# A change to a kernel

A Trainium2 kernel in raw Bass. Each change is traced through the code before it is run; then its result is given, and at the end why.

## The inputs

From the reference program:

~~~python
D_MODEL = 1024
BATCH = 1
SEQ = 512
DEPTH = 2
EPS = 1e-6
MLSTM_HEADS = 4
MLSTM_HEAD_DIM = 128
MLSTM_WIDTH = MLSTM_HEADS * MLSTM_HEAD_DIM
MLSTM_CHUNK = 128
CONV_GROUPS = 4
CONV_CH = D_MODEL // 2
CONV_K = 3
IN0_WIDTH = 4 * MLSTM_WIDTH + 2 * MLSTM_HEADS + 3 * CONV_CH
MIX0_WIDTH = MLSTM_WIDTH + CONV_CH
SB_HEADS = 16
SB_HEAD_DIM = D_MODEL // SB_HEADS
SB_BLOCK = 128
PEER_HEADS = 8
PEER_NKEYS = 128
PEER_EXPERTS = PEER_NKEYS * PEER_NKEYS
PEER_QDIM = 256
PEER_HALF = PEER_QDIM // 2
PEER_TOPK = 16
PEER_TOKEN_BLOCK = 128
kernel_name = "hybrid_mlstm_conv_stickbreak_peer"
_drawn_inputs = setup_inputs
def setup_inputs(seed: int = 0) -> dict:
    key = jax.random.key(seed)
    ks = iter(jax.random.split(key, 40))
    nrm = lambda shape, s: jax.random.normal(next(ks), shape, jnp.float32) * s
    gain = lambda n: 1.0 + 0.02 * jax.random.normal(next(ks), (n,), jnp.float32)
    D = D_MODEL
    inp = {}
    inp["x"] = nrm((BATCH, SEQ, D), 1.0)
    inp["c"] = nrm((BATCH, D), 1.0)
    inp["l0_ada_w"] = nrm((D, 6 * D), 0.2 * D ** -0.5)
    inp["l0_ada_b"] = nrm((6 * D,), 0.01)
    inp["l0_norm_mix"] = gain(D)
    inp["l0_w_in"] = nrm((D, IN0_WIDTH), D ** -0.5)
    inp["l0_b_igate"] = nrm((MLSTM_HEADS,), 0.5)
    inp["l0_b_fgate"] = jnp.linspace(3.0, 6.0, MLSTM_HEADS, dtype=jnp.float32) + nrm((MLSTM_HEADS,), 0.1)
    inp["l0_conv_w"] = nrm((CONV_K, CONV_CH), CONV_K ** -0.5)
    inp["l0_mlstm_norm"] = gain(MLSTM_WIDTH)
    inp["l0_w_out"] = nrm((MIX0_WIDTH, D), MIX0_WIDTH ** -0.5)
    inp["l0_norm_ffn"] = gain(D)
    inp["l0_peer_wq"] = nrm((D, PEER_HEADS * PEER_QDIM), D ** -0.5)
    inp["l0_peer_k1"] = nrm((PEER_NKEYS, PEER_HALF), PEER_HALF ** -0.5)
    inp["l0_peer_k2"] = nrm((PEER_NKEYS, PEER_HALF), PEER_HALF ** -0.5)
    inp["l0_peer_u"] = nrm((PEER_EXPERTS, D), D ** -0.5)
    inp["l0_peer_v"] = nrm((PEER_EXPERTS, D), PEER_HEADS ** -0.5)
    inp["l1_ada_w"] = nrm((D, 6 * D), 0.2 * D ** -0.5)
    inp["l1_ada_b"] = nrm((6 * D,), 0.01)
    inp["l1_norm_mix"] = gain(D)
    inp["l1_w_qkv"] = nrm((D, 3 * D), D ** -0.5)
    inp["l1_q_norm"] = gain(SB_HEAD_DIM)
    inp["l1_k_norm"] = gain(SB_HEAD_DIM)
    inp["l1_w_out"] = nrm((D, D), D ** -0.5)
    inp["l1_norm_ffn"] = gain(D)
    inp["l1_peer_wq"] = nrm((D, PEER_HEADS * PEER_QDIM), D ** -0.5)
    inp["l1_peer_k1"] = nrm((PEER_NKEYS, PEER_HALF), PEER_HALF ** -0.5)
    inp["l1_peer_k2"] = nrm((PEER_NKEYS, PEER_HALF), PEER_HALF ** -0.5)
    inp["l1_peer_u"] = nrm((PEER_EXPERTS, D), D ** -0.5)
    inp["l1_peer_v"] = nrm((PEER_EXPERTS, D), PEER_HEADS ** -0.5)
    return inp
def setup_inputs(seed=0):
    import zlib
    import numpy as np
    out = dict(_drawn_inputs(seed))
    spreads = {}
    factors = {'l0_b_igate': 43.312,
     'l0_mlstm_norm': 2.868,
     'l1_ada_b': 2.75,
     'l1_norm_mix': 3.281,
     'l1_q_norm': 6.577,
     'l1_k_norm': 6.454,
     'l1_norm_ffn': 10.156}
    for name, (base, spread) in spreads.items():
        noise = np.random.default_rng([zlib.crc32(name.encode()), seed]).standard_normal(out[name].shape)
        drawn = base * np.exp(spread * noise) if base else spread * noise
        out[name] = __import__('jax').numpy.asarray(drawn.astype(out[name].dtype))
    for name, factor in factors.items():
        out[name] = (out[name] * factor).astype(out[name].dtype)
    return out
~~~

## The kernel

This version passes the check below. Parts that the changes do not touch are left out, as marked.

~~~python
from contextlib import ExitStack
import concourse.bass as bass
from concourse import mybir
F32 = mybir.dt.float32
F32R = mybir.dt.float32r
BF16 = mybir.dt.bfloat16
U32 = mybir.dt.uint32
ALU = mybir.AluOpType
ACT = mybir.ActivationFunctionType
AX_X = mybir.AxisListType.X
ds = bass.ds
P = 128
SEQ = 512
D = 1024
DC = D // P
EPS = 1e-6
CH = SEQ // P
HEADS = 4
SB_HEADS = 16
HD = D // SB_HEADS
PH = 8
TOPK = 16
# ... lines 23 to 29 stand in the diff
MASKED = -1.0e30
NO_SIGN = 0x7FFFFFFF
N_IN = 29
N_OUT = DC
N_WQ = 2 * PH
N_DENSE = 2 * NKEYS
# ... lines 36 to 39 left out
DENSE0 = WQ0 + N_WQ
# ... lines 41 to 43 left out
DENSE1 = WQ1 + N_WQ
N_TILES = DENSE1 + N_DENSE
WQ = (WQ0, WQ1)
DENSE = (DENSE0, DENSE1)
OUTP = (OUT0, OUT1)
RING = 4
# ... lines 50 to 56 stand in the diff
assert len(EVAC) == N_TILES
def emptied(kind, t):
    return EVAC[:t + 1].count(kind)
def build(nc, stream, x_t, c, ada, ada_b, gains, gate_b, conv_w, mnorm, keys, qk_norm, out_t):
    ctx = ExitStack()
    base = -(-nc.sbuf_base // 64) * 64
    limit = nc.sbuf_usable_end
    place = [base]
    def sb(name, shape, dt=F32):
        size = mybir.dt.size(dt)
        for n in shape[1:]:
            size *= n
        t = nc.alloc_sbuf_tensor_at(name, shape, dt, offset=place[0])
        place[0] += -(-size // 64) * 64
        assert place[0] <= limit, (name, place[0], limit)
        return t
# ... lines 73 to 75 left out
    halfones = sb("halfones", [P, P])
    negtri = sb("negtri", [P, P])
    negones = sb("negones", [P, P])
    masked = sb("masked", [P, P], BF16)
# ... lines 80 to 85 stand in the diff
    scol = sb("scol", [P, 4, DC])
    g1p = sb("g1p", [P, 4, DC])
    gateb = sb("gateb", [HEADS, 2])
# ... lines 89 to 91 left out
    keysT = sb("keysT", [P, 2, 2, NKEYS])
    cvec = sb("cvec", [P, D])
    adacol = sb("adacol", [P, 2])
    grant = sb("grant", [P, 1])
    ada_w = sb("ada_w", [P, 2, D])
    raw = sb("raw", [P, RING, D])
    w_hi = sb("w_hi", [P, RING, D], F32R)
    w_lo = sb("w_lo", [P, RING, D], F32R)
    xT = sb("xT", [P, DC, SEQ])
    h_hi = sb("h_hi", [P, DC, SEQ], F32R)
    h_lo = sb("h_lo", [P, DC, SEQ], F32R)
    arena = place[0]
    KB = 1024
    ada_first = sb("ada_first", [P, 2 * DC, D])
    place[0] = arena + 64 * KB
    sq = sb("sq", [P, 2, SEQ])
    acc = sb("acc", [P, SEQ])
    rstd = sb("rstd", [P, SEQ])
    hw = sb("hw", [P, 2, SEQ])
    place[0] = arena
    qT = sb("qT", [P, HEADS, SEQ])
    kT = sb("kT", [P, HEADS, SEQ])
    vT = sb("vT", [P, HEADS, SEQ])
    oT = sb("oT", [P, HEADS, SEQ])
    rows_at = place[0]
    cbT = sb("cbT", [P, HEADS, SEQ])
    ccT = sb("ccT", [P, HEADS, SEQ])
    chT = sb("chT", [P, HEADS, SEQ])
# ... lines 120 to 127 left out
    hd = sb("hd", [P, 3, SEQ])
    place[0] = rows_at
# ... lines 130 to 136 left out
    assert place[0] <= rows_at + 3 * HEADS * SEQ * 4
    wrow = rrow
    place[0] = arena
    aq = sb("aq", [P, DC, SEQ])
    ak = sb("ak", [P, DC, SEQ])
    av = sb("av", [P, CH, D])
    work_at = place[0]
    qf = sb("qf", [P, 2, SEQ])
    qsq = sb("qsq", [P, 2, SEQ])
    qrs = sb("qrs", [P, SEQ])
    place[0] = work_at
# ... lines 148 to 181 stand in the diff
    def S(name):
        if name not in sems:
            sems[name] = ctx.enter_context(nc.semaphore(name))
        return sems[name]
    landed = [S(f"landed{i}") for i in range(RING)]
    split_hi, split_lo, tile_done = S("split_hi"), S("split_lo"), S("tile_done")
    emptied_sem = {"a": S("emptied_a"), "d": S("emptied_d")}
    def wait(eng, sem, value):
        if isinstance(value, int) and value <= 0:
            return
        eng.wait_ge(sem, value)
    def zbank(h, j):
        return (bank, misc)[h % 2][j]
    block = ctx.enter_context(nc.Block())
    @block.sync
    def _(sp_):
        def load(i, s):
            sp_.dma_start(raw[:, s, :], stream[ds(i * RING + s, 1), :, :].rearrange("a p n -> p (a n)")
                          ).then_inc(landed[s], 16)
        for s in range(RING):
            load(0, s)
        full = N_TILES // RING
        with sp_.Fori(1, full) as i:
            for s in range(RING):
                sp_.wait_ge(split_lo, i * RING + s - RING + 1)
                load(i, s)
        for t in range(full * RING, N_TILES):
            sp_.wait_ge(split_lo, t - RING + 1)
            load(full, t - full * RING)
        sp_.wait_ge(S("out_stored"), 16 * DC)
    @block.gpsimd
    def _(pool):
        def link(ins, n=[0]):
            n[0] += 1
            ins.then_inc(S("pool_link"), 1)
            pool.wait_ge(S("pool_link"), n[0])
# ... lines 218 to 221 left out
        for t in (ident, identb):
            pool.affine_select(out=t[:], in_=t[:], compare_op=ALU.not_equal, fill=1.0, base=0,
                               pattern=[[-1, P]], channel_multiplier=1)
        pool.affine_select(out=rowsel[:], in_=rowsel[:], compare_op=ALU.not_equal, fill=1.0, base=0,
                           pattern=[[-1, HEADS], [0, P]], channel_multiplier=1)
        for t in (negtri, masked):
            pool.affine_select(out=t[:], in_=t[:], compare_op=ALU.is_ge, fill=0.0, base=0,
                               pattern=[[-1, P]], channel_multiplier=1)
        pool.affine_select(out=causal[:], in_=causal[:], compare_op=ALU.is_ge, fill=0.0, base=0,
                           pattern=[[1, P]], channel_multiplier=-1)
        pool.affine_select(out=halfones[:, 0:HD], in_=halfones[:, 0:HD], compare_op=ALU.is_ge, fill=0.0,
                           base=HD - 1, pattern=[[0, HD]], channel_multiplier=-1)
# ... lines 234 to 239 stand in the diff
            pool.tensor_tensor(w_lo[:, s, :], raw[:, s, :], w_hi[:, s, :].bitcast(F32),
                               ALU.subtract).then_inc(split_lo, 1)
        full = N_TILES // RING
        with pool.Fori(0, full) as i:
            for s in range(RING):
                low(i, s)
        for t in range(full * RING, N_TILES):
            low(full, t - full * RING)
    @block.scalar
    def _(act):
        def high(t, off=0):
            if t >= N_TILES:
                return
            s = t % RING
            act.wait_ge(landed[s], 16 * (t // RING + 1) + off * (16 // RING))
            wait(act, tile_done, t - RING + 1 + off)
            act.activation(w_hi[:, s, :], raw[:, s, :], ACT.Copy).then_inc(split_hi, 1)
        def link(ins, n=[0]):
            n[0] += 1
            ins.then_inc(S("act_link"), 1)
            act.wait_ge(S("act_link"), n[0])
# ... lines 261 to 271 left out
        def ada_load(n, off=0):
            wait(act, S("ada_used"), n - 1 + off)
            src = ada[ds(2 * DC + n + off, 1), :, :].rearrange("a p n -> p (a n)")
            act.dma_start(ada_w[:, n % 2, :], src).then_inc(S(f"ada{n % 2}"), 16)
# ... lines 276 to 281 left out
        def norm(tag, x_ready, h_free):
            if x_ready:
                act.wait_ge(*x_ready)
            for k in range(DC):
                wait(act, S(tag + "_acc"), k - 1)
# ... lines 287 to 293 left out
        for m in range(N_IN):
# ... lines 295 to 299 left out
            act.wait_ge(tile_done, t + 1)
            b = bank[t % RING]
            e = emptied_sem["a"]
# ... lines 303 to 345 left out
        def projected_out(layer):
            for m in range(N_OUT):
                high(OUTP[layer] + m + LEAD)
        def peer(layer):
            L = str(layer)
# ... lines 351 to 358 stand in the diff
                high(t + LEAD)
                act.wait_ge(tile_done, t + 1)
                wait(act, S("scores" + L), m - 1)
                act.activation(qs[:, m % 2, :], bank[t % RING][:], ACT.Copy
                               ).then_inc(emptied_sem["a"], 1)
# ... lines 364 to 384 stand in the diff
                    act.activation(stage[:, s, :, 4 * (q % quads):4 * (q % quads) + 4],
                                   misc[q % 4][:].rearrange("p (t e) -> p e t", t=4),
                                   ACT.Copy).then_inc(S("g_out" + L), 1)
                    if q % quads == quads - 1:
                        act.wait_ge(S("g_out" + L), i * (2 * quads) + q + 5)
# ... lines 390 to 433 stand in the diff
        def root(m):
            act.wait_ge(S("qk_var"), m + 1)
            act.activation(qrs[:], qrs[:], ACT.Sqrt).then_inc(S("qk_std"), 1)
# ... lines 437 to 440 left out
        for m in range(N_QKV):
            t = QKV1 + m
            high(t + LEAD)
            act.wait_ge(tile_done, t + 1)
            if m < 2 * DC:
                wait(act, S("qk_done"), m - 1)
                act.activation(qsq[:, m % 2, :], bank[t % RING][:], ACT.Square)
                act.activation(qf[:, m % 2, :], bank[t % RING][:], ACT.Copy
                               ).then_inc(emptied_sem["a"], 1)
            else:
                if m < 2 * DC + 2:
                    act.wait_ge(S("qk_done"), m - 1)
                wait(act, S("av_tp"), m - 2 * DC - 1)
                act.activation(qf[:, m % 2, :], bank[t % RING][:], ACT.Copy
                               ).then_inc(emptied_sem["a"], 1)
# ... lines 456 to 467 left out
        def weights(h):
            for j in range(CH):
                act.wait_ge(S("logw"), CH * h + j + 1)
                wait(act, S("att_out"), h)
# ... lines 472 to 484 left out
        peer(1)
        for m in range(DC):
            act.wait_ge(emptied_sem["d"], emptied("d", N_TILES - 1) - DC + m + 1)
# ... lines 488 to 502 stand in the diff
                wh = w_hi[:, t % RING, k * P:(k + 1) * P]
                wl = w_lo[:, t % RING, k * P:(k + 1) * P]
                pe.matmul(b[:], wh, hi(k), start=(k == 0), stop=False)
# ... lines 506 to 512 stand in the diff
            pe.wait_ge(S(tag + "_acc"), DC)
            pe.matmul(misc[0][:], ones[:], acc[:], start=True, stop=True).then_inc(S(tag + "_sum"), 1)
        pe.wait_ge(S("const_ready"), 1)
        norm("n0")
        for m in range(N_IN):
            h_tile(IN0 + m, ready=(lambda k: pe.wait_ge(S("n0_lo"), k + 1)) if m == 0 else None)
# ... lines 519 to 532 left out
        for h in range(HEADS):
            wait(pe, S("hm"), h)
# ... lines 535 to 542 left out
            wait(pe, S("hm_var"), h)
# ... lines 544 to 546 left out
            pe.wait_ge(S("kw"), h + 1)
# ... lines 548 to 572 left out
                pe.wait_ge(S("mix_lo"), k + 1)
            else:
                pe.wait_ge(S("conv_lo"), k - HEADS + 1)
# ... lines 576 to 582 stand in the diff
                pe.wait_ge(emptied_sem["a"], emptied("a", WQ[layer] + m))
                wait(pe, S("sc" + L), m - 1)
                for k in range(CH):
                    last = pe.matmul(misc[m % 2][:, k * P:(k + 1) * P], qs[:, m % 2, k * P:(k + 1) * P],
                                     keysT[:, layer, m % 2, :], start=True, stop=True)
                last.then_inc(S("scores" + L), 1)
            for m in range(N_WQ):
                h_tile(WQ[layer] + m, ready=(lambda k: pe.wait_ge(S(f"f{L}_lo"), k + 1)) if m == 0 else None)
# ... lines 591 to 634 stand in the diff
            pe.wait_ge(emptied_sem["a"], emptied("a", QKV1 + m))
            wait(pe, S("qk_var"), m - 1)
            pe.matmul(misc[2 + m % 2][:], halfones[:], qsq[:, m % 2, :], start=True, stop=True
                      ).then_inc(S("qk_ss"), 1)
        def turn_v(k):
            pe.wait_ge(emptied_sem["a"], emptied("a", QKV1 + 2 * DC + k))
            wait(pe, S("av_out"), k - 1)
# ... lines 642 to 645 left out
        for m in range(N_QKV):
            h_tile(QKV1 + m, ready=(lambda k: pe.wait_ge(S("n1_lo"), k + 1)) if m == 0 else None)
# ... lines 648 to 694 left out
    def _(dve):
        links = [0]
        def link(ins):
            links[0] += 1
            ins.then_inc(S("dve_link"), 1)
            dve.wait_ge(S("dve_link"), links[0])
        def ada_dot(n, dst, off=0):
            s = n % 2
            dve.wait_ge(S(f"ada{s}"), 16 * (n // 2 + 1) + (off * 8))
            dve.tensor_tensor_reduce(ada_w[:, s, :], ada_w[:, s, :], cvec[:], 1.0, 0.0, ALU.mult, ALU.add,
                                     dst).then_inc(S("ada_used"), 1)
        def columns(n, l, part):
            dve.scalar_tensor_tensor(out=scol[:, n, :], in0=mod[:, l, part + DC:part + 2 * DC], scalar=1.0,
                                     in1=gain[:, n, :], op0=ALU.add, op1=ALU.mult)
        def norm(tag, n, l, part, h_free=None):
# ... lines 710 to 717 left out
            dve.tensor_scalar(rstd[:], misc[0][:], 1.0 / D, EPS, ALU.mult, ALU.add).then_inc(S(tag + "_var"), 1)
            dve.wait_ge(S(tag + "_std"), 1)
            link(dve.reciprocal(rstd[:], rstd[:]))
            def low(k):
                dve.wait_ge(S(tag + "_hi"), k + 1)
                dve.tensor_tensor(h_lo[:, k, :], hw[:, k % 2, :], h_hi[:, k, :].bitcast(F32),
                                  ALU.subtract).then_inc(S(tag + "_lo"), 1)
            for k in range(DC + 1):
                if k < DC:
                    wait(dve, S(tag + "_lo"), k - 1)
                    link(dve.tensor_tensor(hw[:, k % 2, :], xT[:, k, :], rstd[:], ALU.mult))
                    dve.tensor_scalar(hw[:, k % 2, :], hw[:, k % 2, :], scol[:, n, k:k + 1],
                                      mod[:, l, part + k:part + k + 1], ALU.mult, ALU.add
                                      ).then_inc(S(tag + "_h"), 1)
                if k:
                    low(k - 1)
# ... lines 734 to 740 stand in the diff
        dve.wait_ge(S("silu"), 1)
        for n in range(2 * DC):
            if n % 4 == 0:
                dve.wait_ge(S(f"ada_first{n // 4}"), 16)
            last = dve.tensor_tensor_reduce(ada_first[:, n, :], ada_first[:, n, :], cvec[:], 1.0, 0.0,
                                            ALU.mult, ALU.add, mod[:, 0, n:n + 1])
        link(last)
        dve.wait_ge(S("small_landed"), 16 * 7)
        link(dve.tensor_tensor(mod[:, 0, 0:2 * DC], mod[:, 0, 0:2 * DC], adab[:, 0, 0:2 * DC], ALU.add))
        columns(0, 0, 0)
        dve.wait_ge(S("x_landed"), 16)
        link(dve.tensor_scalar(qkn[:, 0:1], qkn[:, 0:1], float(HD) ** -0.5, None, ALU.mult))
        norm("n0", 0, 0, 0)
        for n in range(4 * DC):
            ada_dot(n, mod[:, 0, 2 * DC + n:2 * DC + n + 1])
        dve.wait_ge(S("ada_used"), 4 * DC)
        link(dve.tensor_tensor(mod[:, 0, 2 * DC:], mod[:, 0, 2 * DC:], adab[:, 0, 2 * DC:], ALU.add))
        dve.tensor_scalar(g1p[:, 0, :], mod[:, 0, 2 * DC:3 * DC], 1.0, None, ALU.add)
        dve.tensor_scalar(g1p[:, 1, :], mod[:, 0, 5 * DC:6 * DC], 1.0, None, ALU.add)
        columns(1, 0, 3 * DC)
        dve.wait_ge(emptied_sem["a"], N_IN)
        for k in range(HEADS):
            u, y = ccT[:, k, :], chT[:, k, :]
            link(dve.tensor_tensor(u, ccT[:, k, :], chT[:, k, :], ALU.mult))
            link(dve.tensor_scalar(y, u, convw[:, k, 2:3], None, ALU.mult))
            for n in (1, 2):
                link(dve.scalar_tensor_tensor(out=chT[:, k, n:], in0=ccT[:, k, 0:SEQ - n],
                                              scalar=convw[:, k, 2 - n:3 - n], in1=chT[:, k, n:],
                                              op0=ALU.mult, op1=ALU.add))
            dve.tensor_tensor(y, y, cbT[:, k, :], ALU.mult).then_inc(S("conv"), 1)
# ... lines 771 to 784 left out
        link(dve.scalar_tensor_tensor(out=scanb[:, 0, :, H:], in0=lf[:], scalar=0.0, in1=t1[:],
                                      op0=ALU.min, op1=ALU.subtract))
# ... lines 787 to 818 left out
        for h in range(HEADS):
# ... lines 820 to 823 left out
            last.then_inc(S("kw"), 1)
            dve.wait_ge(S("m_mm"), h + 1)
            wait(dve, S("mix_lo"), h)
# ... lines 827 to 830 left out
            dve.tensor_tensor(w1, qT[:, h, :], misc[2][:], ALU.mult).then_inc(S("qw"), 1)
# ... lines 832 to 843 left out
            dve.tensor_tensor(by_chunk(w0), by_chunk(w0), causal[:].unsqueeze(1).to_broadcast([P, CH, P]),
                              ALU.mult).then_inc(S("pt"), 1)
# ... lines 846 to 850 left out
            dve.tensor_tensor(w1, misc[2][:], w2, ALU.mult).then_inc(S("hm"), 1)
            dve.wait_ge(S("hm_ss"), h + 1)
            dve.tensor_scalar(w2, misc[3][:], 1.0 / P, EPS, ALU.mult, ALU.add).then_inc(S("hm_var"), 1)
            dve.wait_ge(S("hm_std"), h + 1)
            link(dve.reciprocal(w2, w2))
            link(dve.tensor_tensor(w1, w1, w2, ALU.mult))
            dve.scalar_tensor_tensor(out=w0, in0=w1, scalar=mnormc[:, h:h + 1], in1=oT[:, h, :],
                                     op0=ALU.mult, op1=ALU.mult).then_inc(S("mix"), 1)
            dve.wait_ge(S("mix_hi"), h + 1)
            dve.tensor_tensor(h_lo[:, h, :], w0, h_hi[:, h, :].bitcast(F32), ALU.subtract
                              ).then_inc(S("mix_lo"), 1)
        def output(layer):
            for m in range(N_OUT):
                x_update(OUTP[layer] + m, m, 2 * layer)
        def peer(layer):
            L = str(layer)
            norm("f" + L, 2 * layer + 1, layer, 3 * DC)
            def step(instructions):
                for ins in instructions:
                    last = ins()
                link(last)
            def top16(values, spare, v, i):
                r = range(CH)
                step([lambda c=c: dve.max(v(c)[:, 0:8], values(c)) for c in r])
                step([lambda c=c: dve.max_index(i(c)[:, 0:8], v(c)[:, 0:8], values(c)) for c in r] +
                     [lambda c=c: dve.match_replace(spare(c), v(c)[:, 0:8], values(c), LOWEST) for c in r])
                step([lambda c=c: dve.max(v(c)[:, 8:16], spare(c)) for c in r])
                return [lambda c=c: dve.max_index(i(c)[:, 8:16], v(c)[:, 8:16], spare(c)) for c in r]
# ... lines 879 to 885 stand in the diff
                dve.wait_ge(S("ranked" + L), m + 1)
            def choose(h):
                link(dve.tensor_tensor(
                    cand[:].rearrange("p c (a b) -> p c a b", a=TOPK),
                    v16[:, :, h, 0, :].unsqueeze(3).to_broadcast([P, CH, TOPK, TOPK]),
                    v16[:, :, h, 1, :].unsqueeze(2).to_broadcast([P, CH, TOPK, TOPK]), ALU.add))
                step(top16(lambda c: cand[:, c, :], lambda c: cand2[:, c, :],
                           lambda c: topv[:, c, h, :], lambda c: topi[:, c, h, :]))
            for m in range(N_WQ):
# ... lines 895 to 897 left out
            dve.tensor_tensor(ex[:, 2, :, :, :], topv[:], topv[:, :, :, 0:1].to_broadcast([P, CH, PH, TOPK]),
                              ALU.subtract).then_inc(S("gate_arg" + L), 1)
            dve.tensor_scalar(pos[:, 0], topi[:], 4, None, ALU.logical_shift_right)
            link(dve.tensor_scalar(pos[:, 1], topi[:], TOPK - 1, None, ALU.bitwise_and))
            dve.tensor_copy(posf[:], pos[:])
            link(dve.tensor_copy(i16f[:], i16[:]))
            for half in range(2):
                for c_ in range(CH):
                    where = posf[:, half, c_, :, :].unsqueeze(3).to_broadcast([P, PH, TOPK, TOPK])
                    index = i16f[:, c_, :, half, :].unsqueeze(2).to_broadcast([P, PH, TOPK, TOPK])
                    sixteen = iota[:, 0:TOPK].unsqueeze(1).unsqueeze(1).to_broadcast([P, PH, TOPK, TOPK])
                    link(dve.tensor_tensor(pick[:], where, sixteen, ALU.is_equal))
                    link(dve.tensor_tensor(pick[:], pick[:], index, ALU.mult))
                    last = dve.tensor_reduce(ex[:, half, c_, :, :], pick[:], AX_X, ALU.add)
# ... lines 912 to 914 left out
                dve.wait_ge(S("ex" + L), half + 1)
            dve.wait_ge(S("gate_exp" + L), 1)
            link(dve.tensor_reduce(red[:], ex[:, 2, :, :, :], AX_X, ALU.add))
            link(dve.reciprocal(red[:], red[:]))
            dve.tensor_tensor(ex[:, 2, :, :, :], ex[:, 2, :, :, :],
# ... lines 920 to 976 stand in the diff
        dve.tensor_scalar(g1p[:, 2, :], mod[:, 1, 2 * DC:3 * DC], 1.0, None, ALU.add)
        link(dve.tensor_scalar(g1p[:, 3, :], mod[:, 1, 5 * DC:6 * DC], 1.0, None, ALU.add))
        norm("n1", 2, 1, 0)
        for m in range(2 * DC):
            dve.wait_ge(S("qk_ss"), m + 1)
            dve.tensor_scalar(qrs[:], misc[2 + m % 2][:], 1.0 / HD, EPS, ALU.mult, ALU.add
# ... lines 983 to 986 left out
            dve.scalar_tensor_tensor(out=(aq, ak)[which][:, k, :], in0=qf[:, m % 2, :],
                                     scalar=qkn[:, which:which + 1], in1=qrs[:], op0=ALU.mult, op1=ALU.mult
                                     ).then_inc(S("qk_done"), 1)
            dve.wait_ge(S("qk_done"), m + 1)
        def sticks(h):
            if h >= 2:
                dve.wait_ge(S("logw"), CH * (h - 1))
            for j in range(CH):
                dve.wait_ge(S("z"), CH * h + j + 1)
                dve.tensor_scalar(sp[:, h % 2, j, j * P:].bitcast(U32), zbank(h, j)[:, j * P:].bitcast(U32),
# ... lines 997 to 1003 left out
        for h in range(SB_HEADS):
# ... lines 1005 to 1008 left out
            dve.tensor_tensor(h_lo[o:o + HD, h // 2, :], zbank(h, 0)[o:o + HD, :],
                              h_hi[o:o + HD, h // 2, :].bitcast(F32), ALU.subtract).then_inc(S("o_lo"), 1)
# ... lines 1011 to 1013 left out
def kernel(**inputs):
# ... lines 1015 to 1017 left out
    a = {k: np.asarray(v) for k, v in inputs.items()}
    def tiles(w):
        return w.reshape(DC, P, -1, P).transpose(2, 1, 0, 3).reshape(-1, P, D)
# ... lines 1021 to 1030 stand in the diff
    W = HEADS * P
    gate_tile = np.zeros((D, P), w_in.dtype)
    gate_tile[:, 0:HEADS] = w_in[:, 4 * W:4 * W + HEADS]
    gate_tile[:, 32:32 + HEADS] = w_in[:, 4 * W + HEADS:4 * W + 2 * HEADS]
# ... lines 1035 to 1039 left out
    data = {
        "stream": stream,
        "x_t": a["x"].reshape(SEQ, DC, P).transpose(2, 1, 0),
        "c": a["c"].reshape(D),
        "ada": np.concatenate([a[f"l{l}_ada_w"].T.reshape(ADA, P, D) for l in range(2)]),
# ... lines 1045 to 1047 left out
        "conv_w": a["l0_conv_w"].reshape(3, HEADS, P).transpose(2, 1, 0),
# ... lines 1049 to 1054 left out
    args = [nc.dram_tensor(k + "_dram", v.shape, F32, kind="ExternalInput").ap() for k, v in data.items()]
    out_t = nc.dram_tensor("out_dram", (P, DC, SEQ), F32, kind="ExternalOutput").ap()
    build(nc, *args, out_t)
    r = run(nc, [{k + "_dram": v for k, v in data.items()}], core_ids=[0])
    return r.results[0]["out_dram"].transpose(2, 1, 0).reshape(1, SEQ, D)
~~~

## The check

Each version is built for the chip and then run in the instruction-level simulator with its race detector on. The run must end, and the outputs must be finite and agree with the reference within bounds. A version can fail by a data race, a semaphore race, a deadlock, NaN or inf, wrong values, a read of memory that it has not written, or a refusal by the build. The simulator fills memory that was never written with NaN and refuses most reads of bytes that still belong to an earlier tile.

## Change 1, to the kernel above

~~~diff
--- before.py
+++ after.py
@@ -23,7 +23,9 @@
 NKEYS = 128
 GROUP = 8
 NGROUP = NKEYS // GROUP
-UNIT = 4
+V_TURNS = (NGROUP - 4) // 2
+UNIT = 2
+U_EARLY, U_GATES = 40, 64
 BATCH = 64
 NBATCH = SEQ // BATCH
 LOWEST = -3.0e38
@@ -50,7 +52,7 @@
 LEAD = 3
 ADA = 6 * DC
 def evacuators():
-    dense = "a" * GROUP + ("a" * GROUP + "d" * GROUP) * (NGROUP - 1) + "d" * GROUP
+    dense = "a" * NKEYS + "d" * NKEYS
     layer = "d" * N_OUT + "a" * N_WQ + dense
     return "a" * N_IN + layer + "a" * N_QKV + layer
 EVAC = evacuators()
@@ -80,6 +82,7 @@
     causal = sb("causal", [P, P])
     rowsel = sb("rowsel", [HEADS, HEADS, P])
     iota = sb("iota", [P, P])
+    iotab = sb("iotab", [P, P], BF16)
     mod = sb("mod", [P, 2, ADA])
     adab = sb("adab", [P, 2, ADA])
     gain = sb("gain", [P, 4, DC])
@@ -148,34 +151,42 @@
     sp = sb("sp", [P, 2, CH, SEQ])
     att = sb("att", [P, CH, SEQ])
     place[0] = arena
+    sc = sb("sc", [P, N_WQ, CH, NKEYS])
+    place[0] = arena
+    i16f = sb("i16f", [P, CH, PH, 2, TOPK])
+    pos = sb("pos", [P, 2, CH, PH, TOPK], U32)
+    posf = sb("posf", [P, 2, CH, PH, TOPK])
+    pick = sb("pick", [P, PH, TOPK, TOPK])
+    place[0] = arena + N_WQ * SEQ * 4
     qs = sb("qs", [P, 2, SEQ])
-    sc = sb("sc", [P, 2, CH, NKEYS])
     sc2 = sb("sc2", [P, CH, NKEYS])
     v16 = sb("v16", [P, CH, PH, 2, TOPK])
     i16 = sb("i16", [P, CH, PH, 2, TOPK], U32)
-    i16f = sb("i16f", [P, CH, PH, 2, TOPK])
     cand = sb("cand", [P, CH, TOPK * TOPK])
     cand2 = sb("cand2", [P, CH, TOPK * TOPK])
     topv = sb("topv", [P, CH, PH, TOPK])
     topi = sb("topi", [P, CH, PH, TOPK], U32)
-    pos = sb("pos", [P, 2, CH, PH, TOPK], U32)
-    posf = sb("posf", [P, 2, CH, PH, TOPK])
-    pick = sb("pick", [P, PH, TOPK, TOPK])
     ex = sb("ex", [P, 3, CH, PH, TOPK])
     red = sb("red", [P, CH, PH])
+    assert place[0] <= limit - 4 * SEQ * 4
     place[0] = arena
     stage = sb("stage", [P, 2, NKEYS, BATCH])
-    exT = sb("exT", [P, 3, SEQ])
-    one1 = sb("one1", [P, 2, 4, NKEYS])
-    one2 = sb("one2", [P, 2, 4, NKEYS])
+    exT = sb("exT", [P, 5, SEQ])
+    one1 = sb("one1", [P, 2, 4, NKEYS], BF16)
+    one2 = sb("one2", [P, 2, 4, 3, NKEYS], BF16)
+    part = one2[:].rearrange("p a b c d -> p (a b c d)")[:, 0:SEQ]
+    place[0] = limit - 4 * SEQ * 4 - (limit % 64)
+    assert place[0] >= arena + 64 * 1024 + 5 * SEQ * 4 + 8 * 1024 - 64
+    gel = sb("gel", [P, 4, SEQ])
     place[0] = arena
     a_hi = sb("a_hi", [P, 2, GROUP, SEQ], F32R)
     a_lo = sb("a_lo", [P, 2, GROUP, SEQ], F32R)
     gates = sb("gates", [P, 2, NBATCH, UNIT, BATCH])
-    gel = sb("gel", [P, 2, SEQ])
-    prod = sb("prod", [P, SEQ])
+    gin = sb("gin", [P, 2, UNIT, SEQ])
+    assert place[0] <= limit - 4 * SEQ * 4 - (limit % 64)
     g_dram = [nc.dram_tensor(f"g_dram{l}", (NBATCH, P, NKEYS, BATCH), F32, kind="Internal").ap()
               for l in range(2)]
+    gel_dram = [nc.dram_tensor(f"gel_dram{l}", (NKEYS, P, SEQ), F32, kind="Internal").ap() for l in range(2)]
     bank = [ctx.enter_context(nc.psum_tensor(f"bank{i}", [P, SEQ], F32)) for i in range(RING)]
     misc = [ctx.enter_context(nc.psum_tensor(f"misc{i}", [P, SEQ], F32)) for i in range(4)]
     sems = {}
@@ -234,6 +245,8 @@
         pool.affine_select(out=halfones[:, HD:], in_=halfones[:, HD:], compare_op=ALU.is_ge, fill=0.0,
                            base=-HD, pattern=[[0, HD]], channel_multiplier=1)
         pool.iota(iota[:], [[1, P]], base=0, channel_multiplier=0,
+                  allow_small_or_imprecise_dtypes=True)
+        pool.iota(iotab[:], [[1, P]], base=0, channel_multiplier=0,
                   allow_small_or_imprecise_dtypes=True).then_inc(S("const_ready"), 1)
         def low(i, s):
             pool.wait_ge(split_hi, i * RING + s + 1)
@@ -351,8 +364,7 @@
             norm("f" + L, (emptied_sem["d"], emptied("d", OUTP[layer] + N_OUT - 1)), None)
             def scores_out(m):
                 act.wait_ge(S("scores" + L), m + 1)
-                wait(act, S("ranked" + L), m - 1)
-                act.activation(sc[:, m % 2, :, :], misc[m % 2][:].rearrange("p (c n) -> p c n", c=CH),
+                act.activation(sc[:, m, :, :], misc[m % 2][:].rearrange("p (c n) -> p c n", c=CH),
                                ACT.Copy).then_inc(S("sc" + L), 1)
             for m in range(N_WQ):
                 t = WQ[layer] + m
@@ -364,21 +376,46 @@
                 if m:
                     scores_out(m - 1)
             scores_out(N_WQ - 1)
+            t0 = DENSE[layer]
+            stored = [S(f"gel_stored{L}{s}") for s in range(4)]
+            def u_tile(n, off=0):
+                t, s = t0 + n, n % 4
+                high(t + LEAD, off)
+                act.wait_ge(tile_done, t + 1 + off)
+                wait(act, stored[s], 16 * (n // 4) + off * 4)
+                act.activation(gel[:, s, :], bank[t % RING][:], ACT.Gelu).then_inc(emptied_sem["a"], 1)
+                act.wait_ge(emptied_sem["a"], emptied("a", t) + off)
+                act.dma_start(gel_dram[layer][ds(n + off, 1)].rearrange("a p t -> p (a t)"), gel[:, s, :]
+                              ).then_inc(stored[s], 16)
+            for n in range(4):
+                u_tile(n)
+            first = 24
+            with act.Fori(0, (first - 4) // 4) as i:
+                for n in range(4, 8):
+                    u_tile(n, i * 4)
+            for n in range(first, first + 4):
+                u_tile(n)
             act.wait_ge(S("gate_arg" + L), 1)
             act.activation(ex[:, 2, :, :], ex[:, 2, :, :], ACT.Exp).then_inc(S("gate_exp" + L), 1)
+            with act.Fori(0, (U_EARLY - first - 4) // 4) as i:
+                for n in range(first + 4, first + 8):
+                    u_tile(n, i * 4)
+            act.wait_ge(S("ex_tp" + L), 3)
             for n in range(3):
-                act.wait_ge(S("ex_tp" + L), n + 1)
                 act.activation(exT[:, n, :], misc[n][:], ACT.Copy).then_inc(S("exT" + L), 1)
             link(act.activation(grant[:], ones[:, 0:1], ACT.Copy))
             act.activation(grant[:], ones[:, 0:1], ACT.Copy).then_inc(S("g_out" + L), 4)
             for s in range(2):
                 act.wait_ge(S("g_out" + L), 4)
-                act.wait_ge(S(f"stored{L}0"), 16) if s else None
+                if s:
+                    act.wait_ge(S(f"stored{L}0"), 16)
                 act.activation(grant[:], ones[:, 0:1], ACT.Copy).then_inc(S(f"stored{L}{s}"), 16)
             quads = BATCH // 4
             with act.Fori(0, NBATCH // 2) as i:
                 for q in range(2 * quads):
                     s = q // quads
+                    if q % 2 == 0:
+                        u_tile(U_EARLY + q // 2, i * quads)
                     act.wait_ge(S("g_mm" + L), i * (2 * quads) + q + 3)
                     if q % quads == 0:
                         act.wait_ge(S(f"stored{L}{s}"), i * 16 + 16)
@@ -390,44 +427,40 @@
                         act.dma_start(g_dram[layer][ds(i * 2 + s, 1)].rearrange("a p e t -> p (a e t)"),
                                       stage[:, s, :, :].rearrange("p e t -> p (e t)")
                                       ).then_inc(S(f"stored{L}{s}"), 16)
-            for s in range(2):
-                act.wait_ge(S(f"stored{L}{s}"), 16 * (NBATCH // 2) + 16)
-            def load_gates(u, off=0):
+            def load_unit(u, off=0):
                 if not isinstance(off, int) or u >= 2:
-                    act.wait_ge(S("acted" + L), UNIT * (u - 1 + off))
-                act.dma_start(gates[:, u % 2, :, :, :],
-                              g_dram[layer].rearrange("b p e t -> p b e t")[:, :, ds((u + off) * UNIT, UNIT), :]
-                              ).then_inc(S(f"gates{L}{u % 2}"), 16)
-            def u_tiles(t0, g, i=0, turn=0):
+                    act.wait_ge(S("acted" + L), UNIT * (u - 1) + off * UNIT)
+                b = u % 2
+                act.dma_start(gates[:, b, :, :, :], g_dram[layer].rearrange("b p e t -> p b e t")[
+                    :, :, ds(u * UNIT + off * UNIT, UNIT), :]).then_inc(S(f"unit{L}{b}"), 16)
+                act.dma_start(gin[:, b, :, :], gel_dram[layer].rearrange("e p t -> p e t")[
+                    :, ds(u * UNIT + off * UNIT, UNIT), :]).then_inc(S(f"unit{L}{b}"), 16)
+            tail = U_EARLY + U_GATES
+            for n in range(tail, NKEYS):
+                u_tile(n)
+                if n == tail + 7:
+                    for s in range(2):
+                        act.wait_ge(S(f"stored{L}{s}"), 16 * (NBATCH // 2) + 16)
+                    for s in range(4):
+                        act.wait_ge(stored[s], 16 * (2 * GROUP // 4))
+                if n >= tail + 7 and n % 2 and (n - tail - 7) // 2 <= GROUP // UNIT:
+                    load_unit((n - tail - 7) // 2)
+            for s in range(4):
+                act.wait_ge(stored[s], 16 * (NKEYS // 4))
+            def v_tiles(g, first_ada, i=0, turn=0):
                 for k in range(GROUP):
-                    t = t0 + k
-                    high(t + LEAD, 32 * i if turn else 0)
-                    if k % UNIT == 0:
-                        u = g * 2 + k // UNIT + 1
-                        if turn or u < 2 * NGROUP:
-                            load_gates(u, i * 4 if turn else 0)
-                    act.wait_ge(tile_done, t + 1 + (32 * i if turn else 0))
-                    n = g * GROUP + k
-                    if turn or n >= 2:
-                        act.wait_ge(S("acted" + L), n - 1 + (16 * i if turn else 0))
-                    act.activation(gel[:, k % 2, :], bank[t % RING][:], ACT.Gelu
-                                   ).then_inc(emptied_sem["a"], 1)
-            def v_tiles(t0, first_ada, i=0, turn=0):
-                for k in range(GROUP):
-                    high(t0 + k + LEAD, 32 * i if turn else 0)
+                    high(t0 + NKEYS + g * GROUP + k + LEAD, i * 16 if turn else 0)
+                    u = ((g + 1) * GROUP + k) // UNIT + 1
+                    if k % UNIT == 0 and (turn or u < NKEYS // UNIT):
+                        load_unit(u, i * (2 * GROUP // UNIT) if turn else 0)
                     if layer == 0 and k in (0, 2, 4):
-                        ada_load(first_ada + k // 2, 6 * i if turn else 0)
-            t0 = DENSE[layer]
-            load_gates(0)
-            u_tiles(t0, 0)
-            with act.Fori(0, (NGROUP - 2) // 2) as i:
+                        ada_load(first_ada + k // 2, i * 6 if turn else 0)
+            v_tiles(0, 4 * DC)
+            with act.Fori(0, V_TURNS) as i:
                 for half in range(2):
-                    u_tiles(t0 + GROUP + 16 * half, 1 + half, i, 1)
-                    v_tiles(t0 + 2 * GROUP + 16 * half, 4 * DC + 3 * half, i, 1)
-            last = t0 + GROUP + 16 * (NGROUP - 2)
-            u_tiles(last, NGROUP - 1)
-            v_tiles(last + GROUP, 4 * DC + 42)
-            v_tiles(last + 2 * GROUP, 4 * DC + 45)
+                    v_tiles(1 + half, 4 * DC + 3 + 3 * half, i, 1)
+            for g in range(1 + 2 * V_TURNS, NGROUP):
+                v_tiles(g, 4 * DC + 3 * g)
         projected_out(0)
         peer(0)
         norm("n1", (emptied_sem["d"], emptied("d", QKV1 - 1)), None)
@@ -488,15 +521,12 @@
             act.dma_start(out_t[:, m, :], xT[:, m, :]).then_inc(S("out_stored"), 16)
     @block.tensor
     def _(pe):
-        def tile(t, hi, lo, off=0, loop=False, ready=None):
+        def tile(t, hi, lo, off=0, ready=None):
             b = bank[t % RING]
             pe.wait_ge(split_lo, t + 1 + off)
-            if loop == "first":
-                pe.wait_ge(emptied_sem["a"], loop_a + (off // 2))
-                pe.wait_ge(emptied_sem["d"], emptied("d", t + 32 - RING) - 16 + off // 2)
-            elif t >= RING:
+            if t >= RING:
                 k = EVAC[t - RING]
-                pe.wait_ge(emptied_sem[k], emptied(k, t - RING) + (off // 2 if loop else 0))
+                pe.wait_ge(emptied_sem[k], emptied(k, t - RING) + off)
             for k in range(DC):
                 if ready:
                     ready(k)
@@ -506,7 +536,6 @@
                 pe.matmul(b[:], wh, lo(k), start=False, stop=False)
                 mm = pe.matmul(b[:], wl, hi(k), start=False, stop=(k == DC - 1))
             mm.then_inc(tile_done, 1)
-        loop_a = 0
         def h_tile(t, **kw):
             tile(t, lambda k: h_hi[:, k, :], lambda k: h_lo[:, k, :], **kw)
         def norm(tag):
@@ -576,7 +605,6 @@
         for m in range(N_OUT):
             h_tile(OUT0 + m, ready=mixed_ready if m == 0 else None)
         def peer(layer):
-            nonlocal loop_a
             L = str(layer)
             norm("f" + L)
             def scores(m):
@@ -591,44 +619,42 @@
                 if m:
                     scores(m - 1)
             scores(N_WQ - 1)
+            t0 = DENSE[layer]
+            for n in range(4):
+                h_tile(t0 + n)
+            with pe.Fori(0, (U_EARLY - 4) // 4) as i:
+                for n in range(4, 8):
+                    h_tile(t0 + n, off=i * 4)
             for n in range(3):
                 pe.wait_ge(S("ex" + L), n + 1)
                 for k in range(CH):
                     last = pe.transpose(misc[n][:, k * P:(k + 1) * P],
                                         ex[:, n, k, :, :].rearrange("p h k -> p (h k)"), ident[:])
                 last.then_inc(S("ex_tp" + L), 1)
-            pe.wait_ge(S("exT" + L), 3)
-            quads = BATCH // 4
-            with pe.Fori(0, SEQ // 16) as i:
-                for q in range(4):
-                    pe.wait_ge(S("one" + L), i * 4 + q + 1)
-                    pe.wait_ge(S("g_out" + L), i * 4 + q + 1)
+            with pe.Fori(0, U_GATES // 4) as i:
+                for q in range(8):
+                    if q % 2 == 0:
+                        h_tile(t0 + U_EARLY + q // 2, off=i * 4)
+                    pe.wait_ge(S("one" + L), i * 8 + q + 1)
+                    pe.wait_ge(S("g_out" + L), i * 8 + q + 1)
                     for u in range(4):
-                        last = pe.matmul(misc[q][:, u * P:(u + 1) * P], one1[:, q % 2, u, :],
-                                         one2[:, q % 2, u, :], start=True, stop=True)
+                        for n in range(3):
+                            last = pe.matmul(misc[q % 4][:, u * P:(u + 1) * P], one1[:, q % 2, u, :],
+                                             one2[:, q % 2, u, n, :], start=(n == 0), stop=(n == 2))
                     last.then_inc(S("g_mm" + L), 1)
-            def act_tile(t, par, **kw):
-                tile(t, lambda k: a_hi[:, par, k, :], lambda k: a_lo[:, par, k, :], **kw)
-            def v_tiles(t0, g, **kw):
-                off = kw.get("off", 0)
-                pe.wait_ge(S("acted" + L), GROUP * (g + 1) + (off // 2 if kw else 0))
+            for n in range(U_EARLY + U_GATES, NKEYS):
+                h_tile(t0 + n)
+            def v_tiles(g, i=0, turn=0):
+                pe.wait_ge(S("acted" + L), GROUP * (g + 1) + (i * 16 if turn else 0))
                 for k in range(GROUP):
-                    act_tile(t0 + k, g % 2, **kw)
-            t0 = DENSE[layer]
-            for k in range(GROUP):
-                h_tile(t0 + k)
-            loop_a = emptied("a", t0 + GROUP - 1)
-            with pe.Fori(0, (NGROUP - 2) // 2) as i:
+                    tile(t0 + NKEYS + g * GROUP + k, lambda b: a_hi[:, g % 2, b, :],
+                         lambda b: a_lo[:, g % 2, b, :], off=i * 16 if turn else 0)
+            v_tiles(0)
+            with pe.Fori(0, V_TURNS) as i:
                 for half in range(2):
-                    u0 = t0 + GROUP + 16 * half
-                    for k in range(GROUP):
-                        h_tile(u0 + k, off=i * 32, loop="first" if half == 0 and k < RING else True)
-                    v_tiles(u0 + GROUP, half, off=i * 32, loop=True)
-            last = t0 + GROUP + 16 * (NGROUP - 2)
-            for k in range(GROUP):
-                h_tile(last + k)
-            v_tiles(last + GROUP, NGROUP - 2)
-            v_tiles(last + 2 * GROUP, NGROUP - 1)
+                    v_tiles(1 + half, i, 1)
+            for g in range(1 + 2 * V_TURNS, NGROUP):
+                v_tiles(g)
         peer(0)
         norm("n1")
         def square_sums(m):
@@ -734,7 +760,7 @@
         def x_update(t, m, n, off=0):
             dve.wait_ge(tile_done, t + 1 + off)
             if emptied("d", t) > DC:
-                dve.wait_ge(emptied_sem["d"], emptied("d", t) - DC + (off // 2))
+                dve.wait_ge(emptied_sem["d"], emptied("d", t) - DC + off)
             dve.scalar_tensor_tensor(out=xT[:, m, :], in0=bank[t % RING][:], scalar=g1p[:, n, m:m + 1],
                                      in1=xT[:, m, :], op0=ALU.mult, op1=ALU.add
                                      ).then_inc(emptied_sem["d"], 1)
@@ -879,7 +905,7 @@
             def rank(m):
                 h, half = m // 2, m % 2
                 dve.wait_ge(S("sc" + L), m + 1)
-                for ins in top16(lambda c: sc[:, m % 2, c, :], lambda c: sc2[:, c, :],
+                for ins in top16(lambda c: sc[:, m, c, :], lambda c: sc2[:, c, :],
                                  lambda c: v16[:, c, h, half, :], lambda c: i16[:, c, h, half, :]):
                     last = ins()
                 last.then_inc(S("ranked" + L), 1)
@@ -920,57 +946,57 @@
                               red[:].unsqueeze(3).to_broadcast([P, CH, PH, TOPK]), ALU.mult
                               ).then_inc(S("ex" + L), 1)
             dve.wait_ge(S("exT" + L), 3)
-            dve.memset(one1[:, 0, 0, :], 0.0).then_inc(S("g_mm" + L), 2)
+            for n in (2, 3):
+                link(dve.tensor_copy(part, exT[:, n, :]))
+                link(dve.tensor_tensor(exT[:, n + 1, :], exT[:, n, :], part, ALU.subtract))
+                link(dve.tensor_copy(exT[:, n, :], part))
+            dve.memset(one1[:, 0, 0, 0:8], 0.0).then_inc(S("g_mm" + L), 2)
             with dve.Fori(0, SEQ // 16) as i:
                 for q in range(4):
                     dve.wait_ge(S("g_mm" + L), i * 4 + q + 1)
                     for u in range(4):
                         tok = ds(i * 16 + 4 * q + u, 1)
-                        dve.tensor_scalar(one1[:, q % 2, u, :], iota[:], exT[:, 0, tok], None, ALU.is_equal)
-                        last = dve.tensor_scalar(one2[:, q % 2, u, :], iota[:], exT[:, 1, tok],
-                                                 exT[:, 2, tok], ALU.is_equal, ALU.mult)
+                        dve.tensor_scalar(one1[:, q % 2, u, :], iotab[:], exT[:, 0, tok], None, ALU.is_equal)
+                        for n in range(3):
+                            last = dve.tensor_scalar(one2[:, q % 2, u, n, :], iotab[:], exT[:, 1, tok],
+                                                     exT[:, 2 + n, tok], ALU.is_equal, ALU.mult)
                     last.then_inc(S("one" + L), 1)
-            def u_tiles(t0, g, i=0, turn=0):
+            def act_block(n, off=0):
+                u, j, g = n // UNIT, n % UNIT, n // GROUP
+                if j == 0:
+                    dve.wait_ge(S(f"unit{L}{u % 2}"), 32 * (u // 2 + 1) + off * (16 // UNIT))
+                x = gin[:, u % 2, j, :]
+                hi, lo = a_hi[:, g % 2, n % GROUP, :], a_lo[:, g % 2, n % GROUP, :]
+                dve.tensor_tensor(x.rearrange("p (b t) -> p b t", b=NBATCH),
+                                  x.rearrange("p (b t) -> p b t", b=NBATCH),
+                                  gates[:, u % 2, :, j, :], ALU.mult).then_inc(S("product" + L), 1)
+                dve.wait_ge(S("product" + L), 2 * n + 1 + off * 2)
+                dve.tensor_copy(hi, x).then_inc(S("product" + L), 1)
+                dve.wait_ge(S("product" + L), 2 * n + 2 + off * 2)
+                dve.tensor_tensor(lo, x, hi.bitcast(F32), ALU.subtract).then_inc(S("acted" + L), 1)
+            def v_tiles(g, first_ada, i=0, turn=0):
                 for k in range(GROUP):
-                    t = t0 + k
-                    o16 = 16 * i if turn else 0
-                    u = g * 2 + k // UNIT
-                    if k % UNIT == 0:
-                        dve.wait_ge(S(f"gates{L}{u % 2}"), 16 * (u // 2 + 1) + (32 * i if turn else 0))
-                    dve.wait_ge(emptied_sem["a"], emptied("a", t) + o16)
-                    par = g % 2
-                    link3(dve.tensor_tensor(prod[:].rearrange("p (b t) -> p b t", b=NBATCH),
-                                            gel[:, k % 2, :].rearrange("p (b t) -> p b t", b=NBATCH),
-                                            gates[:, u % 2, :, k % UNIT, :], ALU.mult), g, k, i, turn, 0)
-                    link3(dve.tensor_copy(a_hi[:, par, k, :], prod[:]), g, k, i, turn, 1)
-                    dve.tensor_tensor(a_lo[:, par, k, :], prod[:], a_hi[:, par, k, :].bitcast(F32),
-                                      ALU.subtract).then_inc(S("acted" + L), 1)
-                    dve.wait_ge(S("acted" + L), g * GROUP + k + 1 + o16)
-            def link3(ins, g, k, i, turn, n):
-                ins.then_inc(S("product" + L), 1)
-                dve.wait_ge(S("product" + L), 2 * (g * GROUP + k) + n + 1 + (32 * i if turn else 0))
-            def v_tiles(t0, first_ada, i=0, turn=0):
-                for k in range(GROUP):
-                    x_update(t0 + k, k, 2 * layer + 1, i * 32 if turn else 0)
+                    if turn or g < NGROUP - 1:
+                        act_block((g + 1) * GROUP + k, i * 16 if turn else 0)
+                    x_update(DENSE[layer] + NKEYS + g * GROUP + k, k, 2 * layer + 1, i * 16 if turn else 0)
                     if layer == 0 and k in (1, 3, 5):
                         n = first_ada + k // 2
-                        off = 6 * i if turn else 0
+                        off = i * 6 if turn else 0
                         ada_dot(n, adacol[:, n % 2:n % 2 + 1], off)
                         dve.wait_ge(S("ada_used"), n + 1 + off)
-                        dve.tensor_copy(mod[:, 1, ds(n - 4 * DC + off, 1)], adacol[:, n % 2:n % 2 + 1])
-            t0 = DENSE[layer]
-            u_tiles(t0, 0)
-            with dve.Fori(0, (NGROUP - 2) // 2) as i:
+                        dve.tensor_copy(mod[:, 1, ds(n - 4 * DC + off, 1)], adacol[:, n % 2:n % 2 + 1]
+                                        ).then_inc(S("ada_col"), 1)
+                        dve.wait_ge(S("ada_col"), n - 4 * DC + 1 + off)
+            for n in range(GROUP):
+                act_block(n)
+            v_tiles(0, 4 * DC)
+            with dve.Fori(0, V_TURNS) as i:
                 for half in range(2):
-                    u_tiles(t0 + GROUP + 16 * half, 1 + half, i, 1)
-                    v_tiles(t0 + 2 * GROUP + 16 * half, 4 * DC + 3 * half, i, 1)
-            last = t0 + GROUP + 16 * (NGROUP - 2)
-            u_tiles(last, NGROUP - 1)
-            v_tiles(last + GROUP, 4 * DC + 42)
-            v_tiles(last + 2 * GROUP, 4 * DC + 45)
+                    v_tiles(1 + half, 4 * DC + 3 + 3 * half, i, 1)
+            for g in range(1 + 2 * V_TURNS, NGROUP):
+                v_tiles(g, 4 * DC + 3 * g)
         output(0)
         peer(0)
-        link(dve.tensor_copy(adacol[:, 0:1], adacol[:, 1:2]))
         link(dve.tensor_tensor(mod[:, 1, :], mod[:, 1, :], adab[:, 1, :], ALU.add))
         columns(2, 1, 0)
         columns(3, 1, 3 * DC)
@@ -1021,10 +1047,7 @@
     def expert_tiles(u, v):
         ut = u.reshape(P, NKEYS, DC, P).transpose(1, 3, 2, 0).reshape(NGROUP, GROUP, P, D)
         vt = v.reshape(P, NGROUP, GROUP, DC, P).transpose(1, 3, 0, 2, 4).reshape(NGROUP, DC, P, D)
-        order = [ut[0]]
-        for g in range(1, NGROUP):
-            order += [ut[g], vt[g - 1]]
-        return order + [vt[NGROUP - 1]]
+        return [ut.reshape(-1, P, D), vt.reshape(-1, P, D)]
     def col(v, n=D):
         return v.reshape(n // P, P).T
     w_in = a["l0_w_in"]
~~~

### Trace

1. Hunks in order.
- Constants: UNIT 4→2, V_TURNS=(16-4)//2=6, U_EARLY=40, U_GATES=64.
- `evacuators`: a layer's dense tiles become 128 "a", then 128 "d".
- `iotab`, bf16, 256 bytes; Pool fills it, and `const_ready` moves onto that iota.
- Arena: `sc` is one slot per m; `i16f/pos/posf/pick` overlay it; `exT` has 5 rows; `one1/one2` are bf16; `gel` sits at the top; `gin` and `gel_dram` are new.
- ScalarE: `u_tile`, `load_unit`, `v_tiles`; semaphores `gel_stored`, `unit`; the `ranked` wait goes.
- TensorE: `loop` removed; u tiles interleaved with gate quads of three accumulating matmuls; v tiles last; the `exT` wait goes.
- VectorE: `off // 2` becomes `off`; exT split; `act_block`; `ada_col`.
- Host: all u tiles, then all v tiles.

2. Tile numbering. DENSE0 = 29+8+16 = 53 and DENSE1 = 357, both 1 mod 4. u tile n is stream tile 53+n, v tile j is 53+128+j. `ut` flattened gives e = 8g+k and `vt` flattened gives g, then dc, matching the kernel order. Loop steps are 4 or 16 tiles, so `t % RING` stays fixed.

3. Does every u tile get one `high` and one evacuation? ScalarE: 0–3; 5 trips for 4–23; 24–27; 3 trips for 28–39; 4 trips of 16 for 40–103; 104–127. TensorE: 0–3; 9 trips for 4–39; 16 trips of 4 for 40–103; then 104–127. They agree. In trip i, `emptied(k, t-RING)+off` gains 4 per 4 tiles, and `landed` gains off*4 = 16 per ring turn. v tiles: group 0, 6 trips of two for 1–12, then 13–15, with off=16i and 16 "d" increments per trip. Counts close; `high` past tile 612 returns.

4. gel slots. `wait(act, stored[s], 16 * (n // 4) + off * 4)`: n=4 waits 16, n=7 in trip 4 waits 32 (no, the trip offset is 16, so 16+64=80).
The five stores before n=23 in slot 3 (3,7,11,15,19) do make 80. The DMA follows a wait on the activation's own increment, so it reads finished bytes. Each slot has one DMA in flight, so the Trainium skill's DMA warning about two transfers sharing a semaphore is not met.

5. Arena in bytes per partition. `sc` 16*512*4=32768. From 32768: qs 4096, sc2 2048, v16 4096, i16 4096, cand 4096, cand2 4096, topv 2048, topi 2048, ex 6144, red 128; end 65664. Overlay: 4096+4096+4096+8192=20480 within sc. Gate phase: stage 65536, exT 10240, one1 2048, one2 6144; end 83968. v phase: 65536+8192+8192=81920. The assert needs arena space of 83904+8192=92096. Fixed buffers: six of 16384 = 98304; ada_w 8192, cvec 4096, keysT 2048, rowsel 2048; the other constants about 5888, three of them in omitted declarations. Total about 120576. The Trainium skill's SBUF page gives about 208 KiB usable, 212992, leaving about 92416 minus the base. It fits narrowly; exact limit and base are not printed. The `- 64` could admit a 64-byte overlap of gel with one2 only at an exact coincidence, which the printed lines do not establish.

6. Overlays in time. Do the pos/i16f writes hit sc still being read? They follow the last rank and choose on VectorE, with links and `ranked` waits, and ScalarE has finished sc[15] before rank 15. exT covers red, but ScalarE writes exT after `ex_tp` ≥ 3, which follows the last use of red. stage covers ex, whose transposes are then done. gates/gin cover exT/one1/one2: the first `load_unit` is at n=111, after both `stored` waits of 80; the chain one → g_mm → g_out → store covers every reader. a_hi/a_lo cover stage, and `act_block` first waits `unit`. All ordered.

7. Gate quads. Removed `exT` wait: TensorE writes misc only after `one` ≥ 1, and VectorE sets that after `exT` ≥ 3. Quad Q waits g_out Q+1 = 4 grants plus Q-3 copies, so quad Q-4 has left misc[Q%4]. ScalarE waits g_mm Q+3 = 2 grants plus Q+1. VectorE's Q+1 means quad Q-2 is done, freeing one1[Q%2]. Q=0, 64 and 127 work; 16*8 = 32*4 = 4*32 = 128. Could the three matmuls break accumulation? Each u starts and stops before the next start; the PSUM rule that start clears bits, not data, leaves earlier columns intact.

8. Precision of the bf16 gates. `part` is one2's first 512 elements; n=2 yields hi and residual, n=3 splits the residual again. Three 8-bit pieces hold an fp32 weight; each step is linked, so exT[4] is written before use. iotab 0–127 is exact in bf16, and the scalars stay fp32. `part` is overwritten only after the last linked copy.

9. Loading units. Tail n=111,113,115,117,119 give units 0–4. They read gel blocks up to 9, and `stored` ≥ 64 covers 0–15. v group g loads 4g+5…4g+8; g=14 stops at 63. Unit u waits `acted` ≥ 2(u-1): blocks through unit u-2, the same buffer. VectorE waits 32*(u//2+1)+8*off: 16 blocks are 4 units per parity, 128, and off=16 gives 128. Both DMAs are needed for the full 32, and the next unit of that parity comes after consumption. No early satisfaction.

10. Do the engines cycle? ScalarE in group 0: k=0 loads u=5 (acted 8), k=2 u=6 (10), k=4 u=7 (12), k=6 u=8 (14). VectorE k=1 runs block 9 from unit 4, loaded in the tail; k=2 uses unit 5, k=4 unit 6, k=6 unit 7. Block 11 precedes x_update 3, and x_update 2 needs v tile 2, split already. `high(v9)` at k=6 needs v5, whose bank needs x_update 1. In the gate loop a u tile precedes its quad on both engines. Waiting `gate_arg` at ScalarE does not need tiles 28–39. No cycle appears.

11. a_hi reuse: group g+1 writes the parity of g-1, and VectorE has seen tile_done for all of g-1. Products wait 2n+1 and 2n+2; lo increments `acted`, which TensorE waits at 8(g+1)+16i.

12. ada: n runs 32–34, 35–70 in the loop, then 71–79; 48 columns; `ada_col` ends at 48, replacing the removed copy's link. Load 34 waits ada_used 33, given at VectorE k=1. Stays in range: 16+79=95 of 96.

13. Operands: bf16 tensors with fp32 pointer scalars on VectorE and bf16 matmul operands are legal by the Trainium skill. iotab is complete at `const_ready`, which TensorE waits before the norm that VectorE follows.

14. Weighing: the riskiest new access is the unit DMA into bytes that held exT and one1; `act.wait_ge(S(f"stored{L}{s}"), 16 * (NBATCH // 2) + 16)` closes it. The narrow SBUF fit is the remaining doubt. A pass is forecast.

Verdict before the run: it passes the check (chance of passing: 82 in 100).

### Result

The version passed the check.

## Why change 1 passed

A near version failed with a data race:

~~~text
RaceCondition: Single-core race (core 0)
WRITE(exT_132) without proper synchronization with prior op READ(red_130) which is DVE instruction #840, but this WRITE is only synchronized with DVE instructions through #825.
Prior Instruction I-14022 : DVE TensorTensor wait:S[dve_link]>=211 out=[dt.float32@ex_129_set+1024:[[1536, 128], [1, 512]]] in=[dt.float32@ex_129_set+1024:[[1536, 128], [1, 512]], dt.float32@red_130_set:[[32, 128], [1, 32], [0, 16]]] op=AluOpType.mult  update:S[ex0]++1
[cut]
~~~

From that version to this one:

~~~diff
--- before.py
+++ after.py
@@ -401,6 +401,6 @@
                 for n in range(first + 4, first + 8):
                     u_tile(n, i * 4)
+            act.wait_ge(S("ex_tp" + L), 3)
             for n in range(3):
-                act.wait_ge(S("ex_tp" + L), n + 1)
                 act.activation(exT[:, n, :], misc[n][:], ACT.Copy).then_inc(S("exT" + L), 1)
             link(act.activation(grant[:], ones[:, 0:1], ACT.Copy))
~~~

The change is most fragile where `exT` now lies over `red`. From the printed shapes, `red` occupies arena bytes 65536 to 65664, while `exT` starts at 65536, right after the 65536-byte `stage`. So `exT[:, 0, :]` covers `red`.

VectorE reads `red` in the multiply that normalises `ex[:, 2, ...]`, and that instruction gives the third `ex` increment. TensorE does the n=2 transposes only after `pe.wait_ge(S("ex" + L), n + 1)` with n=2, then raises `ex_tp` to 3. The new `act.wait_ge(S("ex_tp" + L), 3)` therefore orders every `exT` write after the multiply.

The near version waited `n + 1` per row. Row 0 could then be written at `ex_tp` 1, which needs only the first `ex` increment. The message names exactly `WRITE(exT_132)` against the `READ(red_130)` of DVE #840, synchronised only through #825. It does not name the row; row 0 is the only one that overlaps.

The kernel before the change had the same per-row wait, but there `red` sat at 57344 to 57472, clear of `exT` at 65536. The deciding rule, that such overlapping accesses need an order, comes from the message; the overview page likewise says engines run in parallel and order only through semaphores.

On a chip. No chip run of this version is shown, and a pass in the simulator leaves that open.

The trace in hindsight. The forecast was right. Step 6 decided it: "ScalarE writes exT after `ex_tp` ≥ 3, which follows the last use of red", with the overlap supported by step 5's byte sums. Step 14 ranked another access, the unit DMA, as riskiest, though step 6 had closed the pair that the near run broke.

Two figures are false. In step 4, "n=7 in trip 4 waits 32"; the value is 16 + 64 = 80, which the same step then gives. In step 5, "three of them in omitted declarations"; the printed code uses six constants whose declarations are left out: `ident`, `identb`, `ones`, `convw`, `mnormc` and `qkn`.

Step 5's "about 5888" rests on omitted declarations, and its limit and base are not printed. The clean build settles that the asserts held. The clean run showed no race from the 64-byte overlap that step 5 left open. Step 6's order after the last `choose` rests partly on left-out lines.

To carry over. When a change re-lays an arena so that a later buffer covers an earlier one such as `red`, check that the first write is ordered after the last reader, directly or through another engine as `ex_tp` ≥ 3 does here, because a per-row wait that was safe at the old addresses may order only an earlier step.
